# Four-layer transformer trunk with three attention kinds and gated feed-forward blocks

A Trainium2 kernel in Tile, and a series of changes to it. Each change is traced through the code, then its result is given.

Two 128-token streams run through four layers, each an attention block (differential, stick-breaking or windowed with sinks) followed by a gated FFN. Every weight unit is loaded once into `stagep`, split into a high and a low F32R tile in `ringp`, and used by both streams; the TensorEngine adds the high-high, high-low and low-high products in PSUM. `Emitter` decides the order in which the code is written: two main generators take units, with stream 0 ahead by at most `LAG`, and spawned tasks write the attention steps when an estimated clock or an event allows. ScalarE, VectorE and GpSimd do the activations, splits, masks and norms, and the FFN's hidden values are transposed by DMA in 16-bit planes, except in the last chunk. Slot rotation by tag and the tracked dependencies between tiles order the engines.

## The inputs

The reference program's inputs, by name, type and shape:

~~~text
x: float32 [1, 256, 1024]
positions: int32 [1, 256]
norm_gains: float32 [4, 4, 1024]
a_w_in: float32 [2, 1024, 3072]
a_w_out: float32 [2, 1024, 1024]
a_lambda: float32 [2, 4, 64]
a_subln: float32 [2, 128]
b_w_in: float32 [1, 1024, 3072]
b_w_out: float32 [1, 1024, 1024]
c_w_in: float32 [1, 1024, 1280]
c_w_out: float32 [1, 1024, 1024]
c_sinks: float32 [1, 16]
ffn_w_gate: float32 [4, 1024, 2816]
ffn_w_up: float32 [4, 1024, 2816]
ffn_w_down: float32 [4, 2816, 1024]
~~~

## The kernel

This version passes the check below.

~~~python
import math
from contextlib import ExitStack
import concourse.bass as bass
import concourse.tile as tile
from concourse import mybir
from concourse._compat import with_exitstack
from concourse.masks import make_identity
F32 = mybir.dt.float32
F32R = mybir.dt.float32r
BF16 = mybir.dt.bfloat16
I32 = mybir.dt.int32
U16 = mybir.dt.uint16
AF = mybir.ActivationFunctionType
ALU = mybir.AluOpType
AX = mybir.AxisListType
PSUM = bass.MemoryType.PSUM
P = 128
D = 1024
KT = D // P
DEPTH = 4
EPS = 1e-6
HIDDEN = 2816
NCH = HIDDEN // 256
NEG = -1.0e30
SCALE = 0.125
THETA = 10000.0
RING = 11
STAGE = 4
AHEAD = 3
LAG = 8
TMP = 8
STEPS = 4
WARM = 30
BANKS = {"tp": 1, "mm": 1, "acc": 2}
COLUMN_NS = 1.0 / 2.4
class Emitter:
    def __init__(self, load_dma, split, n_units, edges):
        self.t = 0.0
        self.load_dma, self.split, self.n, self.edges = load_dma, split, n_units, edges
        self.issued = self.loaded = 0
        self.pos = [0, 0]
        self.ring = {}
        self.events = set()
        self.limit = 0
        self.tasks = []
    def spawn(self, gen):
        self.tasks.append([self.t, gen, None])
    def set(self, key):
        self.events.add(key)
    def fetch(self, n):
        while self.issued < min(n, self.n):
            self.load_dma(self.issued)
            self.issued += 1
    def advance(self):
        free = self.pos[1] + RING
        while self.loaded < min((self.pos[0] + AHEAD if self.pos[0] else 2), free, self.limit):
            self.fetch(self.loaded + STAGE)
            self.ring[self.loaded] = self.split(self.loaded)
            self.loaded += 1
    def run_task(self, task):
        while True:
            try:
                what = task[1].send(None)
            except StopIteration:
                return False
            if what[0] == "d":
                task[0] = self.t + what[1]
                return True
            if what[0] == "e" and what[1] not in self.events:
                task[2] = what[1]
                return True
    def run_main(self, m):
        s = m["s"]
        value = None
        if m["want"] == "w":
            u = self.pos[s]
            value = self.ring[u]
            self.pos[s] += 1
            if s == 1:
                self.ring.pop(u)
            m["want"] = None
        try:
            what = m["gen"].send(value)
        except StopIteration:
            m["done"] = True
            return
        if what[0] == "d":
            m["ready"] = self.t + what[1]
            m["want"] = None
        elif what[0] == "e":
            m["want"] = what[1]
        else:
            m["want"] = "w"
    def can(self, m):
        if m["done"]:
            return False
        if m["want"] is None:
            return True
        if m["want"] == "w":
            s = m["s"]
            lag = self.pos[0] - self.pos[1]
            return self.pos[s] in self.ring and (lag < LAG if s == 0 else lag > 0)
        return m["want"] in self.events
    def run(self, gens):
        mains = [dict(s=s, gen=g, ready=0.0, want=None, done=False) for s, g in enumerate(gens)]
        while True:
            self.advance()
            ran = False
            for task in list(self.tasks):
                if task[2] is not None and task[2] in self.events:
                    task[2] = None
                if task[2] is None and task[0] <= self.t:
                    if not self.run_task(task):
                        self.tasks.remove(task)
                    ran = True
                    break
            if ran:
                continue
            behind = any(self.pos[1] < w <= self.pos[0] for w in self.edges)
            order = mains[::-1] if behind else mains
            if self.pos[1] == 0:
                order = sorted(order, key=lambda m: m["want"] is not None)
            for m in order:
                if self.can(m) and m["ready"] <= self.t:
                    self.run_main(m)
                    ran = True
                    break
            if ran:
                continue
            times = [x[0] for x in self.tasks if x[2] is None] + [m["ready"] for m in mains if self.can(m)]
            if not times:
                assert all(m["done"] for m in mains) and not self.tasks, "the emission is stuck"
                return
            self.t = max(self.t, min(times))
@with_exitstack
def trunk_kernel(ctx, tc, x, positions, norm_gains, a_w_in, a_w_out, a_lambda, a_subln, b_w_in, b_w_out,
                 c_w_in, c_w_out, c_sinks, w_gate, w_up, w_down, out, depth=DEPTH):
    nc = tc.nc
    cst = ctx.enter_context(tc.tile_pool(name="cst", bufs=1))
    ringp = ctx.enter_context(tc.tile_pool(name="ringp", bufs=RING))
    stagep = ctx.enter_context(tc.tile_pool(name="stagep", bufs=STAGE))
    wk = ctx.enter_context(tc.tile_pool(name="wk", bufs=2))
    sm = ctx.enter_context(tc.tile_pool(name="sm", bufs=2))
    ps = ctx.enter_context(tc.tile_pool(name="ps", bufs=1, space=PSUM))
    def bank(tag, s, shape, name):
        return ps.tile(shape, F32, tag=f"{tag}{s}", name=name, bufs=BANKS[tag])
    class Start:
        def __init__(self, engine):
            self.engine, self.on = engine, True
        def __getattr__(self, op):
            call = getattr(self.engine, op)
            def run(*args, **kw):
                i = call(*args, **kw)
                return tc.keep_in_program_order(i) if self.on else i
            return run
    act, dve, pool, pe = (Start(e) for e in (nc.scalar, nc.vector, nc.gpsimd, nc.tensor))
    units, edges = [], []
    def cols_unit(w, kt0, n_kt, c0, n):
        units.append([(0, n_kt * n, w[kt0 * P:(kt0 + n_kt) * P, c0:c0 + n].rearrange("(k p) n -> p k n", p=P), n_kt, n)])
    def chunk512(w, c0):
        for u in range(4):
            cols_unit(w, 2 * u, 2, c0, 512)
    def chunk256(w, c0):
        for u in range(2):
            cols_unit(w, 4 * u, 4, c0, 256)
    def rows_unit(w, kt):
        units.append([(0, 1024, w[kt * P:(kt + 1) * P, :].rearrange("(k p) n -> p k n", p=P), 1, 1024)])
    def gate_up(i, c):
        for u in range(4):
            rows = slice(2 * u * P, (2 * u + 2) * P)
            cols = slice(256 * c, 256 * c + 256)
            units.append([
                (j * 256, 512, w[i, rows, cols].rearrange("(k p) n -> p k n", p=P), 2, 256)
                for j, w in enumerate((w_gate, w_up))])
    def downs(c):
        return range(c - 1, c) if 0 < c < NCH - 2 else range(NCH - 3, NCH) if c == NCH - 1 else ()
    for i in range(depth):
        kind, inst = i % 3, i // 3
        if kind in (0, 1):
            w_in, w_out = (a_w_in[inst], a_w_out[inst]) if kind == 0 else (b_w_in[inst], b_w_out[inst])
            for g in range(2):
                for part in range(3):
                    chunk512(w_in, part * 1024 + 512 * g)
        else:
            w_in, w_out = c_w_in[inst], c_w_out[inst]
            chunk256(w_in, 1024)
            for g in range(4):
                chunk256(w_in, 256 * g)
        edges.append(len(units))
        for kt in range(KT):
            rows_unit(w_out, kt)
        for c in range(NCH):
            gate_up(i, c)
            for d in downs(c):
                for j in range(2):
                    rows_unit(w_down[i], 2 * d + j)
        edges.append(len(units))
    staged = {}
    def load_dma(u):
        t = stagep.tile([P, 1024], F32, tag="stage", name=f"stage_{u}")
        parts = units[u]
        if len(parts) == 1:
            _, _, src, n_kt, n = parts[0]
            nc.sync.dma_start(t.rearrange("p (k n) -> p k n", n=n), src)
        else:
            tv = t.rearrange("p (k g n) -> p k g n", g=2, n=256)
            for j, (_, _, src, _, _) in enumerate(parts):
                nc.sync.dma_start(tv[:, :, j, :], src)
        staged[u] = t
    def split(u):
        t = staged.pop(u)
        hi = ringp.tile([P, 1024], F32R, tag="hi", name=f"hi_{u}")
        lo = ringp.tile([P, 1024], F32R, tag="lo", name=f"lo_{u}")
        act.activation(hi, t, AF.Copy)
        dve.tensor_tensor(lo, t, hi.bitcast(F32), ALU.subtract)
        return hi, lo
    em = Emitter(load_dma, split, len(units), edges)
    zero = wk.tile([P, P], BF16, tag="t2k", name="zero", bufs=TMP)
    dve.memset(zero, 0.0)
    warm = bank("acc", 0, [P, P], "warm")
    for _ in range(WARM):
        nc.tensor.matmul(warm, zero, zero, start=True, stop=True)
    pos_i = sm.tile([P, 2], I32, name="pos_i", bufs=1)
    nc.scalar.dma_start(pos_i, positions.rearrange("b (s p) -> p (b s)", p=P))
    rows = wk.tile([P, P], F32, tag="t2k", name="rows", bufs=TMP)
    nc.scalar.dma_start(rows, norm_gains.rearrange("l n (k p) -> (l n k) p", p=P))
    xs = [cst.tile([P, D], F32, name=f"x_{s}") for s in range(2)]
    for h in range(2):
        nc.sync.dma_start(xs[0][:, 512 * h:512 * h + 512], x[0, 0:P, 512 * h:512 * h + 512])
    em.fetch(2)
    nc.sync.dma_start(xs[1], x[0, P:2 * P, :])
    subr = wk.tile([2, P], F32, tag="t2k", name="subr", bufs=TMP)
    lam_in = wk.tile([P, 2, 2, 2, 64], F32, tag="t2k", name="lam_in", bufs=TMP)
    nsink = sm.tile([P, 16], F32, name="nsink", bufs=1)
    nc.scalar.dma_start(subr, a_subln)
    nc.scalar.dma_start(lam_in, a_lambda.rearrange("i (a b) d -> (i a b d)", b=2).partition_broadcast(P))
    nc.scalar.dma_start(nsink, c_sinks[0].partition_broadcast(P))
    inv = sm.tile([P, 32], F32, name="inv", bufs=1)
    mhalf = sm.tile([P, 8], F32, name="mhalf", bufs=1)
    quarter = sm.tile([P, 1], F32, name="quarter", bufs=1)
    pool.memset(quarter, math.pi / 2)
    act.activation(sm.tile([P, 1], F32, tag="preload", name="preload", bufs=1), quarter, AF.Sin)
    for j in range(32):
        pool.memset(inv[:, j:j + 1], THETA ** (-2.0 * j / 64))
    pool.memset(mhalf, -0.5)
    ident = cst.tile([P, P], F32, name="ident")
    make_identity(nc, ident)
    identb = cst.tile([P, P], BF16, name="identb")
    pool.tensor_copy(identb, ident)
    masks = {n: cst.tile([P, P], BF16, name=f"mask_{n}") for n in ("causal", "strict", "before")}
    for n, op, sign in (("causal", ALU.is_ge, 1), ("strict", ALU.is_gt, 1), ("before", ALU.is_gt, -1)):
        m = masks[n]
        pool.memset(m, 0.0)
        pool.affine_select(out=m, in_=m, compare_op=op, fill=NEG, base=0, pattern=[[-sign, P]], channel_multiplier=sign)
    reset = cst.tile([P, 256], F32, name="reset")
    pool.memset(reset, 0.0)
    pool.memset(reset[:, 255:256], 1.0)
    tpg = bank("acc", 1, [P, P], "tp_gain")
    nc.tensor.transpose(tpg, rows, ident)
    gains = cst.tile([P, P], F32, name="gains")
    gsub = sm.tile([P, 2], F32, name="gsub", bufs=1)
    lam_init = [0.8 - 0.6 * math.exp(-0.3 * i) for i in (0, 3)]
    nlam = sm.tile([P, 2], F32, name="nlam", bufs=1)
    cosf = cst.tile([P, 2, 64], F32, name="cosf")
    sinf = cst.tile([P, 2, 64], F32, name="sinf")
    def tables():
        magic = 12582912.0
        posf = sm.tile([P, 2], F32, name="posf", bufs=1)
        r, k, kh, kl, c = (wk.tile([P, 64], F32, tag="t2k", name=f"rt_{n}", bufs=TMP) for n in ("r", "k", "kh", "kl", "c"))
        dve.tensor_copy(posf, pos_i)
        for s in range(2):
            dve.tensor_scalar(r[:, 32 * s:32 * s + 32], inv, posf[:, s:s + 1], None, ALU.mult)
        dve.tensor_scalar(k, r, 1.0 / (2 * math.pi), magic, ALU.mult, ALU.add)
        dve.tensor_scalar(k, k, -magic, None, ALU.add)
        dve.tensor_scalar(kh, k, 1.0 / 2048, magic, ALU.mult, ALU.add)
        dve.tensor_scalar(kh, kh, -magic, 2048.0, ALU.add, ALU.mult)
        yield
        dve.tensor_tensor(kl, k, kh, ALU.subtract)
        yield
        p0 = math.floor(2 * math.pi * 2.0 ** 9) / 2.0 ** 9
        p1 = math.floor((2 * math.pi - p0) * 2.0 ** 21) / 2.0 ** 21
        p2 = 2 * math.pi - p0 - p1
        for kk, pc in ((kh, p0), (kl, p0), (kh, p1), (kl, p1), (k, p2)):
            dve.scalar_tensor_tensor(r, kk, -pc, r, ALU.mult, ALU.add)
            yield
        lim = 3.1415925
        dve.tensor_scalar(r, r, lim, -lim, ALU.min, ALU.max)
        yield
        act.activation(c, r, AF.Abs)
        rv = r.rearrange("p (s n) -> p s n", s=2)
        cv = c.rearrange("p (s n) -> p s n", s=2)
        for h in range(2):
            act.activation(cosf[:, :, 32 * h:32 * h + 32], cv, AF.Sin, bias=quarter, scale=-1.0)
        act.activation(sinf[:, :, 0:32], rv, AF.Sin, scale=-1.0)
        act.activation(sinf[:, :, 32:64], rv, AF.Sin)
    def scalars():
        lsum = sm.tile([P, 4], F32, tag="lsum", name="lsum", bufs=1)
        lprod = wk.tile([P, 4, 64], F32, tag="t2k", name="lprod", bufs=TMP)
        lv = lam_in.rearrange("p i a b d -> p (i a) b d")
        pool.tensor_tensor(lprod, lv[:, :, 0, :], lv[:, :, 1, :], ALU.mult)
        dve.tensor_reduce(lsum, lprod, AX.X, ALU.add)
        act.activation(lsum, lsum, AF.Exp)
        for j in range(2):
            pool.tensor_scalar(nlam[:, j:j + 1], lsum[:, 2 * j + 1:2 * j + 2], lsum[:, 2 * j:2 * j + 1], -lam_init[j],
                                    ALU.subtract, ALU.add)
        pool.tensor_scalar(nsink, nsink, -1.0, None, ALU.mult)
        tps = bank("acc", 1, [P, 2], "tp_sub")
        nc.tensor.transpose(tps, subr, ident[:2, :2])
        for j in range(2):
            dve.tensor_scalar(gsub[:, j:j + 1], tps[:, j:j + 1], 1.0 - lam_init[j], None, ALU.mult)
    rope_tables = tables()
    next(rope_tables)
    dve.tensor_copy(gains, tpg)
    for _ in range(3):
        next(rope_tables)
    def mm(o, a, b, start, stop, f32=False):
        pe.matmul(o, a, b, start=start, stop=stop)
        n = 1
        for d in o.shape[1:]:
            n *= d
        em.t += n * COLUMN_NS * (4 if f32 else 1)
    def mm3(o, ah, al, bh, bl, first, last):
        mm(o, ah, bh, first, False)
        mm(o, ah, bl, False, False)
        mm(o, al, bh, False, last)
    def transpose(o, i):
        pe.transpose(o, i, ident)
        em.t += P * COLUMN_NS * 4
    def rstd_of(name, s, ss, more=EPS, extra=None):
        u = sm.tile([P, 1], F32, tag=f"u{s}", name=f"u_{name}")
        r = sm.tile([P, 1], F32, tag=f"r{s}", name=f"r_{name}", bufs=3)
        pool.tensor_scalar(u, ss, more, extra, ALU.add, *([ALU.add] if extra else []))
        pool.tensor_tensor(r, u, mhalf[:, 0:1], ALU.pow)
        return r
    def first_halves(s, tps, gs, th, tl, name):
        ys = []
        for half in range(2):
            y = wk.tile([P, 4, P], F32, tag="t2k", name=f"y_{name}_{half}", bufs=TMP)
            dve.tensor_tensor(y, tps[half], gs[half].unsqueeze(2).to_broadcast([P, 4, P]), ALU.mult)
            ys.append(y)
            if s == 0:
                next(rope_tables)
        for half in range(2):
            hs = slice(4 * half, 4 * half + 4)
            act.activation(th[:, hs, :], ys[half], AF.Copy)
            dve.tensor_tensor(tl[:, hs, :], ys[half], th[:, hs, :].bitcast(F32), ALU.subtract)
            if s == 0:
                for _ in rope_tables if half else range(2):
                    next(rope_tables, None)
                em.limit = half + 1
                em.advance()
        em.limit = len(units)
    def pre_norm(s, n, name):
        ss = sm.tile([P, 1], F32, tag=f"ss{s}", name=f"ss_{name}")
        th = wk.tile([P, KT, P], F32R, tag=f"xh{s}", name=f"xh_{name}", bufs=1)
        tl = wk.tile([P, KT, P], F32R, tag=f"xl{s}", name=f"xl_{name}", bufs=1)
        tps, gs = [], []
        for half in range(2):
            tp = bank(("tp", "mm")[half], s, [P, 4, P], f"tp_{name}_{half}")
            for j in range(4):
                kt = 4 * half + j
                transpose(tp[:, j, :], xs[s][:, kt * P:(kt + 1) * P])
            tps.append(tp)
            gs.append(gains[:, n * KT + 4 * half:n * KT + 4 * half + 4])
        if act.on:
            first_halves(s, tps, gs, th, tl, name)
        else:
            for half in range(2):
                for j in range(4):
                    act.activation(th[:, 4 * half + j, :], tps[half][:, j, :], AF.Copy, scale=gs[half][:, j:j + 1])
                for j in range(4):
                    kt = 4 * half + j
                    dve.scalar_tensor_tensor(tl[:, kt, :], tps[half][:, j, :], gs[half][:, j:j + 1], th[:, kt, :].bitcast(F32),
                                             ALU.mult, ALU.subtract)
        junk = wk.tile([P, D], BF16, tag="junk", name=f"junk_{name}", bufs=1)
        act.activation(junk, xs[s], AF.Square, scale=1.0 / 32, accum_out=ss)
        return th, tl, rstd_of(name, s, ss)
    def load_gain(i, n):
        t = wk.tile([P, D], F32, tag="gain", name=f"gain_{i}_{n}")
        nc.sync.dma_start(t, norm_gains[i, n].partition_broadcast(P))
        return t
    gain_tiles = {}
    def gain_of(i, n):
        if (i, n) not in gain_tiles:
            gain_tiles[i, n] = load_gain(i, n)
        return gain_tiles[i, n]
    def post_norm(s, acc, gain, name):
        ss = sm.tile([P, 2], F32, tag=f"ssp{s}", name=f"ssp_{name}")
        junk = wk.tile([P, D], BF16, tag="junk", name=f"junk_{name}", bufs=1)
        mg = [wk.tile([P, 512], F32, tag="t2k", name=f"mg_{name}{h}", bufs=TMP) for h in range(2)]
        for h in range(2):
            act.activation(junk[:, h * 512:(h + 1) * 512], acc[h], AF.Square, scale=1.0 / 32, accum_out=ss[:, h:h + 1])
        r = rstd_of(name, s, ss[:, 0:1], ss[:, 1:2], EPS)
        for h in range(2):
            dve.tensor_tensor(mg[h], acc[h], gain[:, h * 512:(h + 1) * 512], ALU.mult)
        for h in range(2):
            cs = slice(h * 512, (h + 1) * 512)
            dve.scalar_tensor_tensor(xs[s][:, cs], mg[h], r, xs[s][:, cs], ALU.mult, ALU.add)
    def rows_product(acc, ah, al, w, first, last):
        cols = [slice(h * 512, (h + 1) * 512) for h in range(2)]
        if last:
            for h, cs in enumerate(cols):
                mm3(acc[h], ah, al, w[0][:, cs], w[1][:, cs], first, last)
        else:
            for v in range(2):
                for h, cs in enumerate(cols):
                    mm(acc[h], ah, w[v][:, cs], first and v == 0, False)
            for h, cs in enumerate(cols):
                mm(acc[h], al, w[0][:, cs], False, False)
    def out_proj(s, oT, name, last):
        acc = None
        for kt in range(KT):
            yield ("e", (name, "o", kt))
            w = yield ("w",)
            if acc is None:
                yield ("e", (name, "s", last))
                acc = [bank("acc", s, [P, 512], f"acc_{name}_{h}") for h in range(2)]
            oh, ol = (t[:, kt % 4, :] for t in oT[kt // 4])
            rows_product(acc, oh, ol, w, kt == 0, kt == KT - 1)
        return acc
    def project(s, xn, n, units_, name, first):
        b = bank("acc" if first else "mm", s, [P, n], f"mm_{name}")
        per = KT // units_
        for u in range(units_):
            w = yield ("w",)
            js = [(per * u + j, slice(j * n, (j + 1) * n)) for j in range(per)]
            for kt, cs in js:
                for v in range(2):
                    mm(b, xn[0][:, kt, :], w[v][:, cs], kt == 0 and v == 0, False)
            for kt, cs in js:
                mm(b, xn[1][:, kt, :], w[0][:, cs], False, kt == KT - 1)
        return b
    def rope(b, n, cr, sr, name, outs=None):
        t1 = wk.tile([P, n, 64], F32, tag="t2k", name=f"t1_{name}", bufs=TMP)
        t2 = wk.tile([P, n, 64], F32, tag="t2k", name=f"t2_{name}", bufs=TMP)
        bv = b.rearrange("p (h d) -> p h d", d=64)
        dve.tensor_tensor(t1, bv, cr.unsqueeze(1).to_broadcast([P, n, 64]), ALU.mult)
        b4 = b.rearrange("p (h a d) -> p h a d", a=2, d=32)[:, :, ::-1, :]
        s4 = sr.rearrange("p (a d) -> p a d", a=2).unsqueeze(1).to_broadcast([P, n, 2, 32])
        dve.tensor_tensor(t2.rearrange("p h (a d) -> p h a d", a=2), b4, s4, ALU.mult)
        for o in (outs or [t1]):
            dve.tensor_tensor(o, t1, t2, ALU.add)
        return t1
    def scaled_tables(s, r, name):
        tabs = {}
        for which in "kq":
            tabs[which] = [wk.tile([P, 64], F32, tag=f"{n}{which}{s}", name=f"{n}{which}_{name}", bufs=1) for n in ("cr", "sr")]
            for t, f in zip(tabs[which], (cosf, sinf)):
                if which == "k":
                    dve.tensor_scalar(t, f[:, s, :], r, None, ALU.mult)
                else:
                    dve.tensor_scalar(t, f[:, s, :], r, SCALE, ALU.mult, ALU.mult)
        return tabs
    def four_transposes(s, src, dst, name):
        tp = bank("tp", s, [P, 4, P], name)
        for j in range(4):
            transpose(tp[:, j, :], src[:, j * P:(j + 1) * P])
        act.activation(dst, tp, AF.Copy)
    kT, V = {}, {}
    def queries(s, n, name):
        return wk.tile([P, n, P], F32, tag=f"qT{s}", name=f"qT_{name}", bufs=1)
    def score_banks(s, n, name):
        return [bank("acc", s, [P, 2, n], f"sc_{name}{j}") for j in range(2)]
    def score_products(s, sc, q, k, mask):
        for p in range(2):
            for kb in range(s + 1):
                for j in range(2):
                    hs = slice(64 * j, 64 * j + 64)
                    mm(sc[j][:, p, kb * P:(kb + 1) * P], q(p)[hs], k(p, kb)[hs], p == 0 and kb == 0, False, True)
        for j in range(2):
            kbs = [kb for kb in range(s + 1) if mask(kb) is not None]
            for kb in kbs:
                mm(sc[j][:, :, kb * P:(kb + 1) * P], identb, mask(kb).unsqueeze(1).to_broadcast([P, 2, P]), False, kb == kbs[-1])
    def turned_by_dma(h, name):
        planes = wk.tile([P, 2, 256], U16, tag="t2k", name=f"hp_{name}", bufs=TMP)
        pool.tensor_copy(planes, h.bitcast(U16).rearrange("p (n w) -> p w n", w=2))
        tq = wk.tile([P, 4, P], U16, tag="t2k", name=f"hq_{name}", bufs=TMP)
        nc.sync.dma_start_transpose(tq, planes.rearrange("p w n -> p (w n)"))
        t = wk.tile([P, 2, P], F32, tag="t2k", name=f"hx_{name}", bufs=TMP)
        pool.tensor_copy(t.bitcast(U16).rearrange("p b (t w) -> p w b t", w=2), tq.rearrange("p (w b) t -> p w b t", w=2))
        return t
    def two_groups(s, name):
        return [[wk.tile([P, 4, P], F32R, tag=f"o{p}{s}", name=f"o{p}_{name}{g}") for p in "hl"] for g in range(2)]
    def split_rows(oT, sl, src, scale=None):
        hi, lo = oT[0][:, sl, :], oT[1][:, sl, :]
        if scale is None:
            act.activation(hi, src, AF.Copy)
            dve.tensor_tensor(lo, src, hi.bitcast(F32), ALU.subtract)
        else:
            act.activation(hi, src, AF.Copy, scale=scale)
            dve.scalar_tensor_tensor(lo, src, scale, hi.bitcast(F32), ALU.mult, ALU.subtract)
    def layer_a(s, i, xn):
        inst = i // 3
        name = f"a{i}{s}"
        nk = s + 1
        tabs = scaled_tables(s, xn[2], name)
        oT = two_groups(s, name)
        wT, st, qT = {}, {}, {}
        def turned(chunk, g, which):
            t = rope(chunk, 8, *tabs[which], f"{name}{g}{which}")
            yield ("d", 2000)
            dst = None
            if which == "k":
                dst = kT[g, s] = wk.tile([P, 4, P], F32, tag=f"kT{g}{s}", name=f"kT_{name}{g}", bufs=1)
            else:
                dst = qT[g] = queries(s, 4, f"{name}{g}")
            four_transposes(s, t.rearrange("p h d -> p (h d)"), dst, f"tt_{name}{g}{which}")
            em.set((name, which, g))
            if which == "k":
                yield from scores(g)
        def scores(g):
            yield ("e", (name, "q", g))
            if s:
                yield ("e", (f"a{i}0", "k", g))
            yield ("d", 700)
            wT[g] = wk.tile([P, 4, nk, P], F32, tag=f"wT{s}", name=f"wT_{name}{g}", bufs=1)
            l = st[g] = sm.tile([P, 2, 4], F32, tag=f"l{s}", name=f"l_{name}{g}", bufs=2)
            el = st[g, "el"] = sm.tile([P, 4], F32, tag=f"el{s}", name=f"el_{name}{g}", bufs=2)
            ws = {}
            for step in range(3):
                if step < 2:
                    h0 = 2 * step
                    hs = slice(h0, h0 + 2)
                    sc = score_banks(s, nk * P, f"{name}{g}{h0}")
                    score_products(s, sc, lambda p: qT[g][:, h0 + p, :], lambda p, kb: kT[g, kb][:, h0 + p, :],
                                   lambda kb: masks["causal"] if kb == s else None)
                    nm = sm.tile([P, 2, 2], F32, tag=f"nm{s}", name=f"nm_{name}{g}{h0}")
                    e = [wk.tile([P, 2, nk * P], F32, tag="t2k", name=f"e{c}_{name}{g}{h0}", bufs=TMP) for c in range(2)]
                    if step:
                        em.set((name, "s", g))
                    for c in range(2):
                        dve.tensor_reduce(nm[:, c, :], sc[c], AX.X, ALU.max, negate=True)
                    for c in range(2):
                        for h in range(2):
                            act.activation(e[c][:, h, :], sc[c][:, h, :], AF.Exp, bias=nm[:, c, h:h + 1],
                                                 accum_out=l[:, c, h0 + h:h0 + h + 1])
                    r = sm.tile([P, 2], F32, tag=f"rl{s}", name=f"rl_{name}{g}{h0}")
                    dve.reciprocal(r, l[:, 1, hs])
                    dve.scalar_tensor_tensor(r, r, nlam[:, inst:inst + 1], l[:, 0, hs], ALU.mult, ALU.mult)
                    w = ws[step] = wk.tile([P, 2, nk * P], F32, tag=f"as{s}", name=f"w_{name}{g}{h0}", bufs=STEPS)
                    for h in range(2):
                        dve.scalar_tensor_tensor(w[:, h, :], e[1][:, h, :], r[:, h:h + 1], e[0][:, h, :], ALU.mult, ALU.add)
                    yield ("d", 3500)
                if step > 0:
                    if step == 2:
                        yield ("d", 1500)
                    tp = bank("tp", s, [P, 2, nk, P], f"tw_{name}{g}{step}")
                    for h in range(2):
                        for kb in range(nk):
                            transpose(tp[:, h, kb, :], ws[step - 1][:, h, kb * P:(kb + 1) * P])
                    act.activation(wT[g][:, 2 * step - 2:2 * step], tp, AF.Copy)
                    yield ("d", 300)
            lv = l[:, 0, :]
            dve.scalar_tensor_tensor(el, lv, EPS, lv, ALU.mult, ALU.mult)
            em.set((name, "w", g))
        def values(g):
            yield ("e", (name, "w", g))
            if s:
                yield ("e", (f"a{i}0", "v", g))
            yield ("d", 500)
            o = bank("tp", s, [P, 4, P], f"pv_{name}{g}")
            for h in range(4):
                for kb in range(nk):
                    mm(o[:, h, :], wT[g][:, h, kb, :], V[g, kb][:, h * P:(h + 1) * P], kb == 0, kb == nk - 1, True)
            ss = sm.tile([P, 4], F32, tag=f"os{s}", name=f"os_{name}{g}")
            junk = wk.tile([P, D], BF16, tag="junk", name=f"junk_{name}{g}", bufs=1)
            for h in range(4):
                act.activation(junk[:, h * P:(h + 1) * P], o[:, h, :], AF.Square, accum_out=ss[:, h:h + 1])
            dve.scalar_tensor_tensor(ss, ss, 1.0 / P, st[g, "el"], ALU.mult, ALU.add)
            pool.tensor_tensor(ss, ss, mhalf[:, 0:4], ALU.pow)
            on = wk.tile([P, 4, P], F32, tag="t2k", name=f"on_{name}{g}", bufs=TMP)
            dve.tensor_tensor(on, o, ss.unsqueeze(2).to_broadcast([P, 4, P]), ALU.mult)
            yield ("d", 4200)
            tp = bank("tp", s, [P, 4, P], f"to_{name}{g}")
            for h in range(4):
                transpose(tp[:, h, :], on[:, h, :])
            split_rows(oT[g], slice(0, 4), tp, gsub[:, inst:inst + 1])
            yield ("d", 900)
            for h in range(4):
                em.set((name, "o", 4 * g + h))
        for g in range(2):
            for which in "qkv":
                chunk = yield from project(s, xn, 512, 4, f"{name}{g}{which}", g == 0 and which == "q")
                if which == "v":
                    V[g, s] = wk.tile([P, 512], F32, tag=f"V{g}{s}", name=f"V_{name}{g}", bufs=1)
                    act.activation(V[g, s], chunk, AF.Copy, scale=xn[2])
                    em.set((name, "v", g))
                    em.spawn(values(g))
                    yield ("d", 600)
                else:
                    em.spawn(turned(chunk, g, which))
                    yield ("d", 1500)
        return oT, name
    def layer_b(s, i, xn):
        name = f"b{i}{s}"
        nk = s + 1
        n = nk * P
        oT = two_groups(s, name)
        aT, qT = {}, {}
        def turned(chunk, g, which):
            t = wk.tile([P, 512], F32, tag="t2k", name=f"t_{name}{g}{which}", bufs=TMP)
            act.activation(t, chunk, AF.Copy, scale=xn[2])
            yield ("d", 900)
            dst = None
            if which == "k":
                dst = kT[g, s] = wk.tile([P, 4, P], F32, tag=f"kT{g}{s}", name=f"kT_{name}{g}", bufs=1)
            else:
                dst = qT[g] = queries(s, 4, f"{name}{g}")
            four_transposes(s, t, dst, f"tt_{name}{g}{which}")
            em.set((name, which, g))
            if which == "k":
                yield from scores(g)
        def scores(g):
            yield ("e", (name, "q", g))
            if s:
                yield ("e", (f"b{i}0", "k", g))
            yield ("d", 700)
            aT[g] = wk.tile([P, 4, 2, nk, P], F32, tag=f"wT{s}", name=f"aT_{name}{g}", bufs=1)
            as_ = {}
            for step in range(3):
                if step < 2:
                    p0 = 2 * step
                    sc = score_banks(s, n, f"{name}{g}{p0}")
                    score_products(s, sc, lambda p: qT[g][:, p0 + p, :], lambda p, kb: kT[g, kb][:, p0 + p, :],
                                   lambda kb: masks["strict"] if kb == s else None)
                    b, f, sm = [], [], []
                    for j in range(2):
                        f.append(wk.tile([P, 2, n], F32, tag="t2k", name=f"f{j}_{name}{g}{p0}", bufs=TMP))
                        sm.append(wk.tile([P, 2, n], F32, tag="t2k", name=f"s{j}_{name}{g}{p0}", bufs=TMP))
                        b.append(wk.tile([P, 2, n], F32, tag=f"as{s}", name=f"b{j}_{name}{g}{p0}", bufs=STEPS))
                        pool.memset(f[j][:, :, n - 1:n], 0.0)
                    for j in range(2):
                        act.activation(f[j][:, :, 0:n - 1], sc[j][:, :, 1:n], AF.Sigmoid, scale=-SCALE)
                        act.activation(b[j], sc[j], AF.Sigmoid, scale=SCALE)
                    for j in range(2):
                        for p in (1, 0):
                            dve.tensor_tensor_scan(sm[j][:, p, ::-1], f[j][:, p, ::-1],
                                                         reset[:, 256 - n:256][:, ::-1], 0.0, ALU.mult, ALU.max)
                        dve.tensor_tensor(b[j], b[j], sm[j], ALU.mult)
                    as_[step] = b
                    if step:
                        em.set((name, "s", g))
                    yield ("d", 3500)
                if step > 0:
                    if step == 2:
                        yield ("d", 1500)
                    for p in range(2):
                        tp = bank("tp", s, [P, 2, nk, P], f"ta_{name}{g}{2 * step - 2 + p}")
                        for j in range(2):
                            for kb in range(nk):
                                transpose(tp[:, j, kb, :], as_[step - 1][j][:, p, kb * P:(kb + 1) * P])
                        act.activation(aT[g][:, 2 * step - 2 + p], tp, AF.Copy)
                        yield ("d", 300)
            em.set((name, "w", g))
        def values(g):
            yield ("e", (name, "w", g))
            if s:
                yield ("e", (f"b{i}0", "v", g))
            yield ("d", 500)
            o = bank("tp", s, [P, 4, P], f"pv_{name}{g}")
            for p in range(4):
                for j in range(2):
                    for kb in range(nk):
                        mm(o[64 * j:64 * j + 64, p, :], V[g, kb][:, p * P + 64 * j:p * P + 64 * j + 64], aT[g][:, p, j, kb, :],
                           kb == 0, kb == nk - 1, True)
            split_rows(oT[g], slice(0, 4), o)
            yield ("d", 900)
            for h in range(4):
                em.set((name, "o", 4 * g + h))
        for g in range(2):
            for which in "qkv":
                chunk = yield from project(s, xn, 512, 4, f"{name}{g}{which}", g == 0 and which == "q")
                if which == "v":
                    V[g, s] = wk.tile([P, 512], F32, tag=f"V{g}{s}", name=f"V_{name}{g}", bufs=1)
                    act.activation(V[g, s], chunk, AF.Copy, scale=xn[2])
                    em.set((name, "v", g))
                    em.spawn(values(g))
                    yield ("d", 600)
                else:
                    em.spawn(turned(chunk, g, which))
                    yield ("d", 600)
        return oT, name
    def layer_c(s, i, xn):
        name = f"c{i}{s}"
        nk = s + 1
        n = nk * P
        tabs = scaled_tables(s, xn[2], name)
        oT = two_groups(s, name)
        def keys(chunk):
            kd = wk.tile([P, 2, 2, 64], F32, tag="t2k", name=f"kd_{name}", bufs=TMP)
            rope(chunk[:, 0:P], 2, *tabs["k"], f"{name}k", [kd[:, :, 0, :], kd[:, :, 1, :]])
            V["c", s] = wk.tile([P, P], F32, tag=f"V0{s}", name=f"V_{name}", bufs=1)
            act.activation(V["c", s], chunk[:, P:2 * P], AF.Copy, scale=xn[2])
            yield ("d", 1200)
            tp = bank("tp", s, [P, 2, P], f"tk_{name}")
            for c in range(2):
                transpose(tp[:, c, :], kd[:, c].rearrange("p a d -> p (a d)"))
            t = kT["c", s] = wk.tile([P, 2, P], F32, tag=f"kT0{s}", name=f"kT_{name}", bufs=1)
            act.activation(t, tp, AF.Copy)
            em.set((name, "k"))
        def heads(chunk, g):
            t = rope(chunk, 4, *tabs["q"], f"{name}{g}q")
            yield ("d", 1300)
            tp = bank("tp", s, [P, 2, P], f"tq_{name}{g}")
            for p in range(2):
                transpose(tp[:, p, :], t.rearrange("p h d -> p (h d)")[:, p * P:(p + 1) * P])
            qT = queries(s, 2, f"{name}{g}")
            act.activation(qT, tp, AF.Copy)
            yield ("e", (name, "k"))
            if s:
                yield ("e", (f"c{i}0", "k"))
            yield ("d", 700)
            kv = g // 2
            pT = wk.tile([P, 2, 2, nk, P], F32, tag=f"wT{s}", name=f"pT_{name}{g}", bufs=1)
            sc = score_banks(s, n, f"{name}{g}")
            score_products(s, sc, lambda p: qT[:, p, :], lambda p, kb: kT["c", kb][:, kv, :],
                           lambda kb: masks["causal" if kb == s else "before"])
            em.set((name, "s", g))
            nm = sm.tile([P, 2, 2], F32, tag=f"nm{s}", name=f"nm_{name}{g}")
            es = sm.tile([P, 2, 2], F32, tag=f"es{s}", name=f"es_{name}{g}")
            l = sm.tile([P, 2, 2], F32, tag=f"l{s}", name=f"l_{name}{g}")
            sink = nsink[:, 4 * g:4 * g + 4].rearrange("p (b j) -> p j b", j=2)
            for j in range(2):
                dve.tensor_reduce(nm[:, j, :], sc[j], AX.X, ALU.max, negate=True)
            dve.tensor_tensor(nm, nm, sink, ALU.min)
            dve.tensor_tensor(es, nm, sink, ALU.subtract)
            e = [wk.tile([P, 2, n], F32, tag=f"as{s}", name=f"e{j}_{name}{g}", bufs=STEPS) for j in range(2)]
            for j in range(2):
                for p in range(2):
                    act.activation(e[j][:, p, :], sc[j][:, p, :], AF.Exp, bias=nm[:, j, p:p + 1],
                                         accum_out=l[:, j, p:p + 1])
            act.activation(es, es, AF.Exp)
            dve.tensor_tensor(l, l, es, ALU.add)
            dve.reciprocal(l, l)
            for j in range(2):
                dve.tensor_tensor(e[j], e[j], l[:, j, :].unsqueeze(2).to_broadcast([P, 2, n]), ALU.mult)
            yield ("d", 6000)
            for p in range(2):
                tp = bank("tp", s, [P, 2, nk, P], f"tpr_{name}{g}{p}")
                for j in range(2):
                    for kb in range(nk):
                        transpose(tp[:, j, kb, :], e[j][:, p, kb * P:(kb + 1) * P])
                act.activation(pT[:, p], tp, AF.Copy)
                yield ("d", 500)
            o = bank("tp", s, [P, 2, P], f"pv_{name}{g}")
            for p in range(2):
                for j in range(2):
                    for kb in range(nk):
                        mm(o[64 * j:64 * j + 64, p, :], V["c", kb][:, 64 * kv:64 * kv + 64], pT[:, p, j, kb, :],
                           kb == 0, kb == nk - 1, True)
            split_rows(oT[g // 2], slice(2 * (g % 2), 2 * (g % 2) + 2), o)
            yield ("d", 600)
            for h in range(2):
                em.set((name, "o", 2 * g + h))
        for part in range(5):
            chunk = yield from project(s, xn, 256, 2, f"{name}{part}", part == 0)
            if part == 0:
                em.spawn(keys(chunk))
            else:
                em.spawn(heads(chunk, part - 1))
            yield ("d", 2000)
        return oT, name
    def ffn(s, i, xn):
        name = f"f{i}{s}"
        half = sm.tile([P, 1], F32, tag=f"half{s}", name=f"half_{name}", bufs=1)
        hsq = sm.tile([P, 1], F32, tag=f"hsq{s}", name=f"hsq_{name}", bufs=1)
        dve.tensor_scalar(half, xn[2], 0.5, None, ALU.mult)
        dve.tensor_tensor(hsq, half, xn[2], ALU.mult)
        acc = None
        hT = {}
        def down(c):
            nonlocal acc
            for j in range(2):
                w = yield ("w",)
                if acc is None:
                    acc = [bank("acc", s, [P, 512], f"acc_{name}_{q}") for q in range(2)]
                j2 = 2 * (c % 2) + j
                rows_product(acc, hT[c][0][:, j2, :], hT[c][1][:, j2, :], w, c == 0 and j == 0, c == NCH - 1 and j == 1)
            del hT[c]
        for c in range(NCH):
            chunk = yield from project(s, xn, 512, 4, f"{name}{c}", c == 0)
            t = wk.tile([P, 256], F32, tag=f"as{s}", name=f"t_{name}{c}", bufs=STEPS)
            h = wk.tile([P, 256], F32, tag=f"as{s}", name=f"h_{name}{c}", bufs=STEPS)
            act.activation(t, chunk[:, 0:256], AF.Tanh, scale=half)
            dve.scalar_tensor_tensor(t, t, 1.0, chunk[:, 0:256], ALU.add, ALU.mult)
            dve.scalar_tensor_tensor(h, t, hsq, chunk[:, 256:512], ALU.mult, ALU.mult)
            if c == NCH - 1:
                yield from down(c - 2)
                yield from down(c - 1)
            elif c in (0, NCH - 2):
                yield ("d", 2200)
            else:
                yield from down(c - 1)
            if c == NCH - 1:
                t = bank("tp", s, [P, 2, P], f"th_{name}{c}")
                for j in range(2):
                    transpose(t[:, j, :], h[:, j * P:(j + 1) * P])
            else:
                t = turned_by_dma(h, f"{name}{c}")
            if c % 2 == 0:
                hT[c] = hT[c + 1] = [wk.tile([P, 4, P], F32R, tag=f"o{q}{s}", name=f"hT{q}_{name}{c}") for q in "hl"]
            split_rows(hT[c], slice(2 * (c % 2), 2 * (c % 2) + 2), t)
        yield ("d", 700)
        yield from down(NCH - 1)
        return acc
    def stream(s):
        if s:
            yield ("d", 1500)
        for i in range(depth):
            kind = i % 3
            xn = pre_norm(s, 4 * i, f"n{i}{s}")
            yield ("d", 600)
            if i == 0 and s:
                scalars()
                act.on = dve.on = pool.on = pe.on = False
            gain = gain_of(i, 1)
            oT, name = yield from (layer_a, layer_b, layer_c)[kind](s, i, xn)
            acc = yield from out_proj(s, oT, name, (1, 1, 3)[kind])
            post_norm(s, acc, gain, f"m{i}{s}")
            yield ("d", 4000)
            gain = gain_of(i, 3)
            xn = pre_norm(s, 4 * i + 2, f"q{i}{s}")
            yield ("d", 600)
            acc = yield from ffn(s, i, xn)
            post_norm(s, acc, gain, f"e{i}{s}")
            if i < depth - 1:
                yield ("d", 4000)
        for h in range(2):
            cs = slice(h * 512, (h + 1) * 512)
            nc.sync.dma_start(out[0, s * P:(s + 1) * P, cs], xs[s][:, cs])
    em.run([stream(0), stream(1)])
_INS = ["x", "positions", "norm_gains", "a_w_in", "a_w_out", "a_lambda", "a_subln", "b_w_in", "b_w_out", "c_w_in",
        "c_w_out", "c_sinks", "ffn_w_gate", "ffn_w_up", "ffn_w_down"]
_OUTS = [((1, 256, 1024), "float32")]
def kernel(**inputs):
    import numpy as _np
    import concourse.bacc as _bacc
    from concourse.bass_utils import run_bass_kernel_spmd as _run
    nc = _bacc.Bacc("TRN2", target_bir_lowering=False, num_devices=1, dynamic_dma_scratch_size=1024)
    arrays, args = {}, []
    for name in _INS:
        a = _np.ascontiguousarray(inputs[name])
        arrays[f"in_{name}_dram"] = a
        args.append(nc.dram_tensor(f"in_{name}_dram", a.shape, mybir.dt.from_np(a.dtype), kind="ExternalInput").ap())
    for j, (shape, dtype) in enumerate(_OUTS):
        dt = mybir.dt.from_np(_np.dtype(dtype))
        args.append(nc.dram_tensor(f"out_{j}_dram", shape, dt, kind="ExternalOutput").ap())
    with tile.TileContext(nc) as tc:
        trunk_kernel(tc, *args)
    r = _run(nc, [arrays], core_ids=[0])
    return r.results[0]["out_0_dram"]
~~~

## The check

Each version is built for the chip and then run in the instruction-level simulator with its race detector on. The run must end, and the outputs must be finite and agree with the reference within bounds. A version can fail by a data race (a PSUM bank conflict among them), a semaphore race, a deadlock, NaN or inf, wrong values, a read of memory that it has not written, or a refusal by the build. The simulator fills memory that was never written with NaN and refuses most reads of bytes that still belong to an earlier tile. Tile gives a tile its slot at its first write; tiles of one tag take their slots in the order in which the code first writes them, while other ready work may be reordered; a deadlock over slots is found when the kernel is built.

## Change 1, to the kernel above

~~~diff
--- before.py
+++ after.py
@@ -28,7 +28,7 @@
 STAGE = 4
 AHEAD = 3
 LAG = 8
-TMP = 8
+TMP = 10
 STEPS = 4
 WARM = 30
 BANKS = {"tp": 1, "mm": 1, "acc": 2}
~~~

The change raises `TMP` from 8 to 10, so the tag `t2k` in pool `wk` rotates through ten slots instead of eight. Two things are to be checked: whether the enlarged `wk` fits in SBUF beside `cst`, `ringp`, `stagep` and `sm`, and whether every first write of a `t2k` tile waits only on releases that can occur before it.

Per partition, `wk` holds `t2k` at 2 KiB times `TMP`, now 20 KiB. Beside it stand `xh`/`xl` 16, `junk` 2, `gain` 8, the eight `cr`/`sr` tables 2, `qT` 4, `kT` 8, `V` 8, `oh`/`ol` 16, `wT0` and `wT1` 4 + 8, and `as0` and `as1` 4 + 8. The sum is 108 KiB.

Allocated before it are `cst` with 12 KiB (the two `x_` tiles take 8), `ringp` with 11 × 8 = 88 KiB and `stagep` with 4 × 4 = 16 KiB, together 116. The SBUF page of the Trainium skill gives 224 KiB per partition on trn2 and takes the DMA-descriptor scratch out of that; here `dynamic_dma_scratch_size=1024` makes it 1 KiB. At most 107 KiB remain for a pool of 108, and `sm` would still have to follow.

The first-write order adds no fault: a `t2k` tile now waits until fewer than ten older tiles hold slots instead of fewer than eight, which weakens every wait. The space for `wk` is what is missing, and the build cannot place the pool.

Verdict: the build refuses it.

Result: the version was refused by the build.

~~~text
ValueError: Not enough space for pool "wk" with 108 kb per partition, max_allocated=0 in MemoryType.SB. There was 106.84375 kb per partition left
  Pool allocated at kernel.py:142
  line 849, in kernel: trunk_kernel(tc, *args)
~~~

## Change 2, to the kernel above

~~~diff
--- before.py
+++ after.py
@@ -184,8 +184,8 @@
         else:
             w_in, w_out = c_w_in[inst], c_w_out[inst]
             chunk256(w_in, 1024)
-            for g in range(4):
-                chunk256(w_in, 256 * g)
+            for g in range(2):
+                chunk512(w_in, 512 * g)
         edges.append(len(units))
         for kt in range(KT):
             rows_unit(w_out, kt)
~~~

The change lists layer C's query weights as two 512-column chunks of four units each instead of four 256-column chunks of two units each. Two things are to be checked: whether the row tiles and columns in each unit match what `project(s, xn, 256, 2, ...)` slices from it, and whether `units` and `edges` keep the count that the two streams consume.

`chunk512` calls `cols_unit(w, 2 * u, 2, c0, 512)`, so a query unit now holds row tiles 2u and 2u+1, each 512 columns wide and one after the other. Layer C still calls `project(s, xn, 256, 2, ...)`: `per` is 4, and for j = 0 to 3 activation tile 4u+j meets columns 256j to 256j+255 of the unit. In the first unit, slice 0 is row tile 0, columns 0–255, which pairs correctly. Slice 1 is row tile 0 again, columns 256–511, multiplied with activation tile 1. Slices 2 and 3 are row tile 1, multiplied with activation tiles 2 and 3. The second unit sets row tiles 2 and 3 against activation tiles 4 to 7, so row tiles 4 to 7 never enter part 1's sum.

The counts agree: 4 × 2 = 8 query units become 2 × 4 = 8, and `edges` keeps its values. Every slice lies inside the 1024-element tile, so no step blocks or is refused. The run ends, but layer C's queries are sums of mismatched products, and the scores, the attention output and `out` follow them.

Verdict: it gives wrong values.

Result: the version gave wrong values.

~~~text
output 0 (1, 256, 1024): relative error 2.620e-01 (under 2e-2 is asked for); farthest at (0, 43, 426): -3.866358995437622 for 1.22365403175354
~~~

## Change 3, to the kernel above

~~~diff
--- before.py
+++ after.py
@@ -418,8 +418,8 @@
             oh, ol = (t[:, kt % 4, :] for t in oT[kt // 4])
             rows_product(acc, oh, ol, w, kt == 0, kt == KT - 1)
         return acc
-    def project(s, xn, n, units_, name, first):
-        b = bank("acc" if first else "mm", s, [P, n], f"mm_{name}")
+    def project(s, xn, n, units_, name, first, tag="mm"):
+        b = bank("acc" if first else tag, s, [P, n], f"mm_{name}")
         per = KT // units_
         for u in range(units_):
             w = yield ("w",)
@@ -471,14 +471,14 @@
             kbs = [kb for kb in range(s + 1) if mask(kb) is not None]
             for kb in kbs:
                 mm(sc[j][:, :, kb * P:(kb + 1) * P], identb, mask(kb).unsqueeze(1).to_broadcast([P, 2, P]), False, kb == kbs[-1])
-    def turned_by_dma(h, name):
-        planes = wk.tile([P, 2, 256], U16, tag="t2k", name=f"hp_{name}", bufs=TMP)
-        pool.tensor_copy(planes, h.bitcast(U16).rearrange("p (n w) -> p w n", w=2))
-        tq = wk.tile([P, 4, P], U16, tag="t2k", name=f"hq_{name}", bufs=TMP)
-        nc.sync.dma_start_transpose(tq, planes.rearrange("p w n -> p (w n)"))
-        t = wk.tile([P, 2, P], F32, tag="t2k", name=f"hx_{name}", bufs=TMP)
-        pool.tensor_copy(t.bitcast(U16).rearrange("p b (t w) -> p w b t", w=2), tq.rearrange("p (w b) t -> p w b t", w=2))
-        return t
+    def by_dma(src, n, name):
+        planes = wk.tile([P, 2, n * P], U16, tag="t2k", name=f"hp_{name}", bufs=TMP)
+        pool.tensor_copy(planes, src.bitcast(U16).rearrange("p (n w) -> p w n", w=2))
+        turned = wk.tile([P, 2, n, P], U16, tag="t2k", name=f"hq_{name}", bufs=TMP)
+        nc.sync.dma_start_transpose(turned.rearrange("p w b t -> p (w b) t"), planes.rearrange("p w n -> p (w n)"))
+        return turned
+    def words(dst, turned):
+        pool.tensor_copy(dst.bitcast(U16).rearrange("p b (t w) -> p w b t", w=2), turned)
     def two_groups(s, name):
         return [[wk.tile([P, 4, P], F32R, tag=f"o{p}{s}", name=f"o{p}_{name}{g}") for p in "hl"] for g in range(2)]
     def split_rows(oT, sl, src, scale=None):
@@ -770,6 +770,7 @@
         hT = {}
         def down(c):
             nonlocal acc
+            yield ("e", (name, "h", c))
             for j in range(2):
                 w = yield ("w",)
                 if acc is None:
@@ -777,29 +778,34 @@
                 j2 = 2 * (c % 2) + j
                 rows_product(acc, hT[c][0][:, j2, :], hT[c][1][:, j2, :], w, c == 0 and j == 0, c == NCH - 1 and j == 1)
             del hT[c]
+        def turn(c, h):
+            yield ("d", 2600)
+            turned = by_dma(h, 2, f"{name}{c}")
+            yield ("d", 4200)
+            if c % 2 == 0:
+                hT[c] = hT[c + 1] = [wk.tile([P, 4, P], F32R, tag=f"o{q}{s}", name=f"hT{q}_{name}{c}") for q in "hl"]
+            t = wk.tile([P, 2, P], F32, tag="t2k", name=f"hx_{name}{c}", bufs=TMP)
+            words(t, turned)
+            split_rows(hT[c], slice(2 * (c % 2), 2 * (c % 2) + 2), t)
+            em.set((name, "h", c))
         for c in range(NCH):
-            chunk = yield from project(s, xn, 512, 4, f"{name}{c}", c == 0)
+            chunk = yield from project(s, xn, 512, 4, f"{name}{c}", c == 0, ("tp", "mm")[c % 2])
             t = wk.tile([P, 256], F32, tag=f"as{s}", name=f"t_{name}{c}", bufs=STEPS)
             h = wk.tile([P, 256], F32, tag=f"as{s}", name=f"h_{name}{c}", bufs=STEPS)
             act.activation(t, chunk[:, 0:256], AF.Tanh, scale=half)
             dve.scalar_tensor_tensor(t, t, 1.0, chunk[:, 0:256], ALU.add, ALU.mult)
             dve.scalar_tensor_tensor(h, t, hsq, chunk[:, 256:512], ALU.mult, ALU.mult)
-            if c == NCH - 1:
-                yield from down(c - 2)
-                yield from down(c - 1)
-            elif c in (0, NCH - 2):
-                yield ("d", 2200)
-            else:
-                yield from down(c - 1)
-            if c == NCH - 1:
-                t = bank("tp", s, [P, 2, P], f"th_{name}{c}")
-                for j in range(2):
-                    transpose(t[:, j, :], h[:, j * P:(j + 1) * P])
-            else:
-                t = turned_by_dma(h, f"{name}{c}")
-            if c % 2 == 0:
-                hT[c] = hT[c + 1] = [wk.tile([P, 4, P], F32R, tag=f"o{q}{s}", name=f"hT{q}_{name}{c}") for q in "hl"]
-            split_rows(hT[c], slice(2 * (c % 2), 2 * (c % 2) + 2), t)
+            if c < NCH - 1:
+                em.spawn(turn(c, h))
+            for d in downs(c):
+                if d < NCH - 1:
+                    yield from down(d)
+        tp = bank("mm", s, [P, 2, P], f"th_{name}")
+        for j in range(2):
+            transpose(tp[:, j, :], h[:, j * P:(j + 1) * P])
+        hT[c] = [wk.tile([P, 4, P], F32R, tag=f"o{q}{s}", name=f"hT{q}_{name}{c}") for q in "hl"]
+        split_rows(hT[c], slice(2 * (c % 2), 2 * (c % 2) + 2), tp)
+        em.set((name, "h", c))
         yield ("d", 700)
         yield from down(NCH - 1)
         return acc
~~~

The change moves the FFN's DMA transposes into spawned `turn` tasks, makes `down` wait for an event per chunk, and alternates the projection's bank between `tp` and `mm`. Two things are to be checked: whether the `as{s}` slot of `h` stays live until `by_dma` has read it without blocking later chunks, and whether `hT[c]` is written before `down(c)` reads it.

`as{s}` has `STEPS` = 4 slots and each chunk first-writes `t_` and `h_`, so chunk c+2 reuses what chunk c held. Below the last chunk, `h` has one reader, `pool.tensor_copy(planes, ...)` in `by_dma`, emitted 2600 after the spawn. The next `project` advances the clock by 24 matmuls of 512 columns, 5120 in four steps of 1280, and `run` serves due tasks before any main step. After the third step 3840 have passed, so the copy is emitted before chunk c+1 writes its own `t_`. The slot is live until that read. The copy's `planes` needs a `t2k` slot; across a yield a `turn` keeps one `t2k` tile, `hq_`, for 4200 against 5120 or more between chunks, while the kernel above already fits layer A's `t` and `on` tiles of both streams in the same eight slots.

`down(c)` first yields `("e", (name, "h", c))`, and `can` resumes the main only when that key is in `events`. `turn` emits `words` and `split_rows` into `hT[c]` and only then calls `em.set`. An odd chunk finds the pair assigned by the preceding even `turn`, which started at least 5120 earlier with the same delays. Chunk 10 is written, and its event set, in the main itself before `down(NCH - 1)`. Every read of `hT[c]` therefore follows its writes.

Verdict: it passes the check.

Result: the version passed the check.

## Change 4, on top of change 3

~~~diff
--- before.py
+++ after.py
@@ -184,8 +184,8 @@
         else:
             w_in, w_out = c_w_in[inst], c_w_out[inst]
             chunk256(w_in, 1024)
-            for g in range(4):
-                chunk256(w_in, 256 * g)
+            for g in range(2):
+                chunk512(w_in, 512 * g)
         edges.append(len(units))
         for kt in range(KT):
             rows_unit(w_out, kt)
@@ -698,22 +698,26 @@
             t = kT["c", s] = wk.tile([P, 2, P], F32, tag=f"kT0{s}", name=f"kT_{name}", bufs=1)
             act.activation(t, tp, AF.Copy)
             em.set((name, "k"))
-        def heads(chunk, g):
-            t = rope(chunk, 4, *tabs["q"], f"{name}{g}q")
-            yield ("d", 1300)
-            tp = bank("tp", s, [P, 2, P], f"tq_{name}{g}")
-            for p in range(2):
-                transpose(tp[:, p, :], t.rearrange("p h d -> p (h d)")[:, p * P:(p + 1) * P])
-            qT = queries(s, 2, f"{name}{g}")
-            act.activation(qT, tp, AF.Copy)
+        def heads(chunk, kv):
+            t = rope(chunk, 8, *tabs["q"], f"{name}{kv}q")
+            yield ("d", 2000)
+            qT = queries(s, 4, f"{name}{kv}")
+            four_transposes(s, t.rearrange("p h d -> p (h d)"), qT, f"tq_{name}{kv}")
             yield ("e", (name, "k"))
             if s:
                 yield ("e", (f"c{i}0", "k"))
             yield ("d", 700)
-            kv = g // 2
-            pT = wk.tile([P, 2, 2, nk, P], F32, tag=f"wT{s}", name=f"pT_{name}{g}", bufs=1)
+            e = weights(qT, kv, 2 * kv)
+            yield ("d", 3500)
+            e2 = weights(qT, kv, 2 * kv + 1)
+            yield ("d", 2500)
+            yield from values(e, kv, 2 * kv)
+            yield ("d", 1500)
+            yield from values(e2, kv, 2 * kv + 1)
+        def weights(qT, kv, g):
             sc = score_banks(s, n, f"{name}{g}")
-            score_products(s, sc, lambda p: qT[:, p, :], lambda p, kb: kT["c", kb][:, kv, :],
+            q0 = 2 * (g % 2)
+            score_products(s, sc, lambda p: qT[:, q0 + p, :], lambda p, kb: kT["c", kb][:, kv, :],
                            lambda kb: masks["causal" if kb == s else "before"])
             em.set((name, "s", g))
             nm = sm.tile([P, 2, 2], F32, tag=f"nm{s}", name=f"nm_{name}{g}")
@@ -734,7 +738,9 @@
             dve.reciprocal(l, l)
             for j in range(2):
                 dve.tensor_tensor(e[j], e[j], l[:, j, :].unsqueeze(2).to_broadcast([P, 2, n]), ALU.mult)
-            yield ("d", 6000)
+            return e
+        def values(e, kv, g):
+            pT = wk.tile([P, 2, 2, nk, P], F32, tag=f"wT{s}", name=f"pT_{name}{g}", bufs=1)
             for p in range(2):
                 tp = bank("tp", s, [P, 2, nk, P], f"tpr_{name}{g}{p}")
                 for j in range(2):
@@ -752,8 +758,9 @@
             yield ("d", 600)
             for h in range(2):
                 em.set((name, "o", 2 * g + h))
-        for part in range(5):
-            chunk = yield from project(s, xn, 256, 2, f"{name}{part}", part == 0)
+        for part in range(3):
+            n_cols = 512 if part else 256
+            chunk = yield from project(s, xn, n_cols, n_cols // 128, f"{name}{part}", part == 0)
             if part == 0:
                 em.spawn(keys(chunk))
             else:
~~~

The change projects layer C's queries in two 512-column chunks, and each `heads` task now computes two groups' `weights` before their `values`. Two things are to be checked: whether the four `as{s}` slots are released by already emitted `values` when the second task's `weights` write theirs, and whether the units from `chunk512` match the slices that `project` takes.

`weights` first-writes two `e` tiles, so the first task fills all four `as{s}` slots. Group 2's pair needs group 0's slots, which the `tpr_` transposes of group 0's `values` free; those use nothing that group 2's waiting step holds. The units match too: `chunk512` stores two row tiles of 512 columns, and `project` with `n_cols` 512 and four units takes two slices of 512.

What decides is `tp1` (one bank) and `wT1` (`bufs=1`), shared by stream 1's two tasks with only the clock between them. By its own delays and matmul time, the first task reaches group 1's `values` 20333 after its `rope` and that group's `pv_` 2707 later. The second task is spawned 2000 + 5120 later and reaches group 2's `values` after 13820 more, at 20940, inside that span.

Group 2's first `tpr_` therefore takes `tp1` ahead of group 1's `pv_`. It keeps the bank until its copy writes group 2's `pT`. That `pT` waits for `wT1`, held by group 1's `pT` until the `pv_` matmuls read it. Those matmuls wait for `tp1`, so the circle is closed.

Verdict: it deadlocks.

Result: the version deadlocked.

~~~text
DeadlockException: Deadlock detected!
Tile gain_3_1_8553 (needed by I-8554, InstDMACopy from kernel.py::380) is waiting for a slot of tag 'gain' of pool 'wk' (bufs=2); all of that tag's slots are held by gain_2_1_5933, gain_2_3_6804.
Tile pv_c211_6672 (needed by I-6673, InstMatmult from kernel.py::153) is waiting for a slot of tag 'tp1' of pool 'ps' (bufs=1); all of that tag's slots are held by tpr_c2120_6666.
Tile pT_c212_6665 (needed by I-6671, InstActivation from kernel.py::153) is waiting for a slot of tag 'wT1' of pool 'wk' (bufs=1); all of that tag's slots are held by pT_c211_6639.
[cut]
~~~

## Change 5, on top of change 3

This one passes the check and is taken as given; later changes start from it.

~~~diff
--- before.py
+++ after.py
@@ -28,7 +28,7 @@
 STAGE = 4
 AHEAD = 3
 LAG = 8
-TMP = 8
+TMP = 10
 STEPS = 4
 WARM = 30
 BANKS = {"tp": 1, "mm": 1, "acc": 2}
@@ -376,14 +376,9 @@
         act.activation(junk, xs[s], AF.Square, scale=1.0 / 32, accum_out=ss)
         return th, tl, rstd_of(name, s, ss)
     def load_gain(i, n):
-        t = wk.tile([P, D], F32, tag="gain", name=f"gain_{i}_{n}")
+        t = gain_tiles[i, n] = wk.tile([P, D], F32, tag="gain", name=f"gain_{i}_{n}", bufs=1)
         nc.sync.dma_start(t, norm_gains[i, n].partition_broadcast(P))
-        return t
     gain_tiles = {}
-    def gain_of(i, n):
-        if (i, n) not in gain_tiles:
-            gain_tiles[i, n] = load_gain(i, n)
-        return gain_tiles[i, n]
     def post_norm(s, acc, gain, name):
         ss = sm.tile([P, 2], F32, tag=f"ssp{s}", name=f"ssp_{name}")
         junk = wk.tile([P, D], BF16, tag="junk", name=f"junk_{name}", bufs=1)
@@ -478,7 +473,9 @@
         nc.sync.dma_start_transpose(turned.rearrange("p w b t -> p (w b) t"), planes.rearrange("p w n -> p (w n)"))
         return turned
     def words(dst, turned):
-        pool.tensor_copy(dst.bitcast(U16).rearrange("p b (t w) -> p w b t", w=2), turned)
+        n = dst.shape[1]
+        pool.tensor_copy(dst.bitcast(U16).rearrange("p b (t w) -> p w b t", w=2),
+                         turned.rearrange("p w (b k) t -> p w b (k t)", b=n))
     def two_groups(s, name):
         return [[wk.tile([P, 4, P], F32R, tag=f"o{p}{s}", name=f"o{p}_{name}{g}") for p in "hl"] for g in range(2)]
     def split_rows(oT, sl, src, scale=None):
@@ -504,7 +501,14 @@
                 dst = kT[g, s] = wk.tile([P, 4, P], F32, tag=f"kT{g}{s}", name=f"kT_{name}{g}", bufs=1)
             else:
                 dst = qT[g] = queries(s, 4, f"{name}{g}")
-            four_transposes(s, t.rearrange("p h d -> p (h d)"), dst, f"tt_{name}{g}{which}")
+            t = t.rearrange("p h d -> p (h d)")
+            if g == 0 or which == "q":
+                halves = by_dma(t, 4, f"{name}{g}{which}")
+                yield ("d", 5500)
+                words(dst, halves)
+                yield ("d", 1500)
+            else:
+                four_transposes(s, t, dst, f"tt_{name}{g}{which}")
             em.set((name, which, g))
             if which == "k":
                 yield from scores(g)
@@ -544,6 +548,12 @@
                 if step > 0:
                     if step == 2:
                         yield ("d", 1500)
+                    if g == 0:
+                        halves = by_dma(ws[step - 1].rearrange("p h n -> p (h n)"), 2 * nk, f"{name}{g}w{step}")
+                        yield ("d", 5500)
+                        words(wT[g][:, 2 * step - 2:2 * step].rearrange("p h k t -> p h (k t)"), halves)
+                        yield ("d", 1500)
+                        continue
                     tp = bank("tp", s, [P, 2, nk, P], f"tw_{name}{g}{step}")
                     for h in range(2):
                         for kb in range(nk):
@@ -571,9 +581,16 @@
             on = wk.tile([P, 4, P], F32, tag="t2k", name=f"on_{name}{g}", bufs=TMP)
             dve.tensor_tensor(on, o, ss.unsqueeze(2).to_broadcast([P, 4, P]), ALU.mult)
             yield ("d", 4200)
-            tp = bank("tp", s, [P, 4, P], f"to_{name}{g}")
-            for h in range(4):
-                transpose(tp[:, h, :], on[:, h, :])
+            if g == 0:
+                halves = by_dma(on.rearrange("p h d -> p (h d)"), 4, f"{name}{g}o")
+                yield ("d", 5500)
+                tp = wk.tile([P, 4, P], F32, tag="t2k", name=f"to_{name}{g}", bufs=TMP)
+                words(tp, halves)
+                yield ("d", 1500)
+            else:
+                tp = bank("tp", s, [P, 4, P], f"to_{name}{g}")
+                for h in range(4):
+                    transpose(tp[:, h, :], on[:, h, :])
             split_rows(oT[g], slice(0, 4), tp, gsub[:, inst:inst + 1])
             yield ("d", 900)
             for h in range(4):
@@ -606,7 +623,13 @@
                 dst = kT[g, s] = wk.tile([P, 4, P], F32, tag=f"kT{g}{s}", name=f"kT_{name}{g}", bufs=1)
             else:
                 dst = qT[g] = queries(s, 4, f"{name}{g}")
-            four_transposes(s, t, dst, f"tt_{name}{g}{which}")
+            if g == 0 or which == "q":
+                halves = by_dma(t, 4, f"{name}{g}{which}")
+                yield ("d", 5500)
+                words(dst, halves)
+                yield ("d", 1500)
+            else:
+                four_transposes(s, t, dst, f"tt_{name}{g}{which}")
             em.set((name, which, g))
             if which == "k":
                 yield from scores(g)
@@ -644,6 +667,14 @@
                 if step > 0:
                     if step == 2:
                         yield ("d", 1500)
+                    if g == 0:
+                        halves = [by_dma(b.rearrange("p h n -> p (h n)"), 2 * nk, f"{name}{g}a{step}{j}")
+                                  for j, b in enumerate(as_[step - 1])]
+                        yield ("d", 6500)
+                        for j in range(2):
+                            words(aT[g][:, 2 * step - 2:2 * step, j].rearrange("p h k t -> p h (k t)"), halves[j])
+                        yield ("d", 2500)
+                        continue
                     for p in range(2):
                         tp = bank("tp", s, [P, 2, nk, P], f"ta_{name}{g}{2 * step - 2 + p}")
                         for j in range(2):
@@ -819,17 +850,21 @@
             if i == 0 and s:
                 scalars()
                 act.on = dve.on = pool.on = pe.on = False
-            gain = gain_of(i, 1)
+            if i == 0 and s == 0:
+                load_gain(0, 1)
             oT, name = yield from (layer_a, layer_b, layer_c)[kind](s, i, xn)
             acc = yield from out_proj(s, oT, name, (1, 1, 3)[kind])
-            post_norm(s, acc, gain, f"m{i}{s}")
+            post_norm(s, acc, gain_tiles[i, 1], f"m{i}{s}")
+            if s:
+                load_gain(i, 3)
             yield ("d", 4000)
-            gain = gain_of(i, 3)
             xn = pre_norm(s, 4 * i + 2, f"q{i}{s}")
             yield ("d", 600)
             acc = yield from ffn(s, i, xn)
-            post_norm(s, acc, gain, f"e{i}{s}")
+            post_norm(s, acc, gain_tiles[i, 3], f"e{i}{s}")
             if i < depth - 1:
+                if s:
+                    load_gain(i + 1, 1)
                 yield ("d", 4000)
         for h in range(2):
             cs = slice(h * 512, (h + 1) * 512)
~~~

## Change 6, on top of change 5

~~~diff
--- before.py
+++ after.py
@@ -581,16 +581,9 @@
             on = wk.tile([P, 4, P], F32, tag="t2k", name=f"on_{name}{g}", bufs=TMP)
             dve.tensor_tensor(on, o, ss.unsqueeze(2).to_broadcast([P, 4, P]), ALU.mult)
             yield ("d", 4200)
-            if g == 0:
-                halves = by_dma(on.rearrange("p h d -> p (h d)"), 4, f"{name}{g}o")
-                yield ("d", 5500)
-                tp = wk.tile([P, 4, P], F32, tag="t2k", name=f"to_{name}{g}", bufs=TMP)
-                words(tp, halves)
-                yield ("d", 1500)
-            else:
-                tp = bank("tp", s, [P, 4, P], f"to_{name}{g}")
-                for h in range(4):
-                    transpose(tp[:, h, :], on[:, h, :])
+            tp = bank("tp", s, [P, 4, P], f"to_{name}{g}")
+            for h in range(4):
+                transpose(tp[:, h, :], on[:, h, :])
             split_rows(oT[g], slice(0, 4), tp, gsub[:, inst:inst + 1])
             yield ("d", 900)
             for h in range(4):
~~~

The change returns the transposes of group 0's normalised attention output in `layer_a` from DMA to the TensorEngine, as group 1 already does. Two things are to be checked: whether the single `tp` bank can pass from `pv_` to `to_` amid the other tasks' uses without a circular wait, and whether every first write of the remaining `t2k` tiles still waits only on releases that can occur before it.

The readers of `pv_`, four `AF.Square` activations and the product into `on`, are emitted in the step that writes it. `to_` is written by four transposes and read by `split_rows` within one step too. In the 4200 between them other tasks may use `tp`. The tightest is group 1's `tw_`, whose copy needs the single `wT{s}` slot, held by group 0 until its `pv_` matmuls have read it. Those matmuls precede `to_` in the same task and do not wait for it. `split_rows` fills `oh`/`ol`, whose earlier holders are FFN `hT` tiles with every `down` already emitted. The bank passes on with no edge back.

Group 0's value task drops three `t2k` tiles, `hp_`, `hq_` and the SBUF `to_`, and keeps only `on` across a yield. The key, score and value tasks of a group follow one another, so with the query task each group keeps at most two tiles across yields, four per stream. A running step adds at most two, giving 6 + 4 = 10 = `TMP`. Group 1's `pv_` therefore also finds a slot for its `on` while group 0's `on` waits for `tp`.

Verdict: it passes the check.

Result: the version passed the check.
